# A change to a kernel

A Trainium2 kernel in Tile. Each change is traced through the code before it is run; then its result is given, and at the end why.

## The inputs

From the reference program:

~~~python
D_MODEL = 1024
BATCH = 1
SEQ = 256
DEPTH = 2
N_A_LAYERS = DEPTH // 2
N_B_LAYERS = DEPTH - N_A_LAYERS
D_FF = 4 * D_MODEL
NORM_EPS = 1e-6
CHUNK = 128
SGU_WIDTH = D_MODEL
SGU_GROUPS = 8
SGU_GROUP_DIM = SGU_WIDTH // SGU_GROUPS
N_HEADS = 16
N_KV_HEADS = 4
HEADS_PER_GROUP = N_HEADS // N_KV_HEADS
HEAD_DIM = D_MODEL // N_HEADS
CMP_BLOCK = 32
CMP_STRIDE = 16
CMP_HIDDEN = 4 * HEAD_DIM
SEL_BLOCK = 64
N_SELECT = 16
WINDOW = 512
Q_BLOCK = 16
N_BRANCH = 3
FORCE_SCORE = 1e4
kernel_name = 'yoco_gmlp_nsa_hybrid'
_drawn_inputs = setup_inputs
def setup_inputs(seed: int = 0) -> dict:
    key = jax.random.key(seed)
    ks = jax.random.split(key, 32)
    f32 = jnp.float32
    D = D_MODEL
    n = lambda k, shape, s: jax.random.normal(k, shape, f32) * s
    HD = N_HEADS * HEAD_DIM
    return {
        'x': n(ks[0], (BATCH, SEQ, D), 1.0),
        'c': n(ks[1], (BATCH, D), 1.0),
        'ada_w': n(ks[2], (DEPTH, D, 6 * D), D ** -0.5),
        'ada_b': n(ks[3], (DEPTH, 6 * D), 0.05),
        'norm_g': 1.0 + n(ks[4], (DEPTH, 4, D), 0.1),
        'a_w_in': n(ks[5], (N_A_LAYERS, D, 2 * SGU_WIDTH), D ** -0.5),
        'a_ln_g': 1.0 + n(ks[6], (N_A_LAYERS, SGU_WIDTH), 0.1),
        'a_ln_b': n(ks[7], (N_A_LAYERS, SGU_WIDTH), 0.05),
        'a_w_s': n(ks[8], (N_A_LAYERS, SGU_GROUPS, CHUNK, CHUNK), CHUNK ** -0.5),
        'a_b_s': 1.0 + n(ks[9], (N_A_LAYERS, SGU_GROUPS, CHUNK), 0.1),
        'a_w_out': n(ks[10], (N_A_LAYERS, SGU_WIDTH, D), SGU_WIDTH ** -0.5),
        'kv_ada_w': n(ks[11], (D, 2 * D), D ** -0.5),
        'kv_ada_b': n(ks[12], (2 * D,), 0.05),
        'kv_norm_g': 1.0 + n(ks[13], (D,), 0.1),
        'kv_w': n(ks[14], (D, 2 * N_BRANCH * N_KV_HEADS * HEAD_DIM), D ** -0.5),
        'cmp_pos': n(ks[15], (2, CMP_BLOCK, HEAD_DIM), 0.5),
        'cmp_w1': n(ks[16], (2, CMP_BLOCK * HEAD_DIM, CMP_HIDDEN), (CMP_BLOCK * HEAD_DIM) ** -0.5),
        'cmp_b1': n(ks[17], (2, CMP_HIDDEN), 0.05),
        'cmp_w2': n(ks[18], (2, CMP_HIDDEN, HEAD_DIM), CMP_HIDDEN ** -0.5),
        'cmp_b2': n(ks[19], (2, HEAD_DIM), 0.05),
        'b_w_in': n(ks[20], (N_B_LAYERS, D, HD + N_BRANCH * N_HEADS), D ** -0.5),
        'b_w_out': n(ks[21], (N_B_LAYERS, HD, D), HD ** -0.5),
        'ff_w_in': n(ks[22], (DEPTH, D, D_FF), D ** -0.5),
        'ff_w_out': n(ks[23], (DEPTH, D_FF, D), D_FF ** -0.5),
    }
def setup_inputs(seed=0):
    import zlib
    import numpy as np
    out = dict(_drawn_inputs(seed))
    spreads = {}
    factors = {'a_ln_b': 3.981, 'cmp_b1': 6.759, 'cmp_b2': 3.673}
    for name, (base, spread) in spreads.items():
        noise = np.random.default_rng([zlib.crc32(name.encode()), seed]).standard_normal(out[name].shape)
        drawn = base * np.exp(spread * noise) if base else spread * noise
        out[name] = __import__('jax').numpy.asarray(drawn.astype(out[name].dtype))
    for name, factor in factors.items():
        out[name] = (out[name] * factor).astype(out[name].dtype)
    return out
~~~

## The kernel

This version passes the check below. Parts that the changes do not touch are left out, as marked.

~~~python
from contextlib import ExitStack, contextmanager
import concourse.bass as bass
import concourse.tile as tile
from concourse import mybir
from concourse.masks import make_identity
from concourse._compat import with_exitstack
F32 = mybir.dt.float32
F32R = mybir.dt.float32r
AF = mybir.ActivationFunctionType
ALU = mybir.AluOpType
AX = mybir.AxisListType
PSUM = bass.MemoryType.PSUM
P = 128
D = 1024
KB = D // P
T = 256
FF = 4096
EPS = 1e-6
NEG = -1e30
RING = 7
LAG = (5, 7, 5, 7)
MORE = 5
ADA_PE = {"sh10", "sc10", "g10", "sh20", "g11", "sh21", "sc21"}
HOLD = (7, 2)
HF = 1
HNAMES = ('ff', 'kv')
RA = (8, 1)
LA = (6, 3)
SETUP = ((2, 1), (3, 0), (2, 2))
SHUN = ('kv_0', 'kv_512', 'kv_1024', 'ain')
CB = 1
ALT = {"bout_7"}
INA = ()
RAW = 6
SY = [(0, g, 2) for g in range(4)] + [(1, g, h) for g in range(3) for h in (1, 3)]
OC = 0
MP = ()
MS = 0
PRI = 1000
RATES = (1.5, 0.6, 0.9, 0.3)
@with_exitstack
def trunk(ctx: ExitStack, tc: tile.TileContext, x, c, ada_w, ada_b, norm_g, a_w_in, a_ln_g, a_ln_b,
          a_w_s, a_b_s, a_w_out, kv_ada_w, kv_ada_b, kv_norm_g, kv_w, cmp_pos, cmp_w1, cmp_b1,
          cmp_w2, cmp_b2, b_w_in, b_w_out, ff_w_in, ff_w_out, out):
    nc = tc.nc
    cp = ctx.enter_context(tc.tile_pool(name="cp", bufs=1))
    rawp = ctx.enter_context(tc.tile_pool(name="rawp", bufs=RAW))
    wp = ctx.enter_context(tc.tile_pool(name="wp", bufs=RING))
    hp = ctx.enter_context(tc.tile_pool(name="hp", bufs=2))
    accp = ctx.enter_context(tc.tile_pool(name="accp", bufs=1))
    tp = ctx.enter_context(tc.tile_pool(name="tp", bufs=4))
    rp = ctx.enter_context(tc.tile_pool(name="rp", bufs=3))
    gp = ctx.enter_context(tc.tile_pool(name="gp", bufs=2))
    sp = ctx.enter_context(tc.tile_pool(name="sp", bufs=14))
    psY = ctx.enter_context(tc.tile_pool(name="psY", bufs=4, space=PSUM))
    psA = ctx.enter_context(tc.tile_pool(name="psA", bufs=2, space=PSUM))
    psT = ctx.enter_context(tc.tile_pool(name="psT", bufs=2, space=PSUM))
    def tmp(name, dt=F32, shape=(P, D)):
        return tp.tile(list(shape), dt, tag="tmp", name=name)
    def pt_tile(name, dt=F32):
        return psT.tile([P, 512], dt, tag="t", name=name)
    def y_tile(name):
        return psY.tile([P, 512], F32, tag="y", name=name)
    def half(hf):
        return slice(hf * 512, hf * 512 + 512)
    def blocks(ap):
        return ap.rearrange("p (k q) -> p k q", q=P)
    xs = [cp.tile([P, D], F32, tag=f"x{ck}", name=f"x{ck}") for ck in range(2)]
    rows = tmp("rows", shape=(P, 2, P))
    crow = rp.tile([KB, P], F32, tag="r", name="crow")
    nc.scalar.dma_start(crow, c.rearrange("b (k p) -> (b k) p", p=P))
    ident = cp.tile([P, P], F32, tag="ident", name="ident")
    make_identity(nc, ident)
    identr = cp.tile([P, P], F32R, tag="identr", name="identr")
    nc.vector.tensor_copy(identr, ident)
    ones = cp.tile([P, P], F32, tag="ones", name="ones")
    nc.gpsimd.memset(ones, 1.0)
    mhalf = cp.tile([P, 1], F32, tag="mhalf", name="mhalf")
    nc.gpsimd.memset(mhalf, -0.5)
    sel = cp.tile([P, 2, P], F32, tag="sel", name="sel")
# ... lines 81 to 83 left out
    maskn = cp.tile([P, 2, P], F32R, tag="maskn", name="maskn")
# ... lines 85 to 89 left out
    cval = cp.tile([P, 2, 16], F32, tag="cval", name="cval")
    cneg = cp.tile([P, 2, 16], F32, tag="cneg", name="cneg")
    nc.gpsimd.memset(cval, 1.0)
    nc.gpsimd.memset(cneg, 0.0)
    for t_, fill in ((cval, 0.0), (cneg, NEG)):
        nc.gpsimd.affine_select(out=t_, in_=t_, compare_op=ALU.is_ge, fill=fill, base=-31,
                                pattern=[[P, 2], [-16, 16]], channel_multiplier=1)
    pt = pt_tile("pt_c")
    nc.tensor.transpose(pt[:, 0:KB], crow, ident[:KB, :KB])
    ccol = cp.tile([P, KB], F32, tag="ccol", name="ccol")
    nc.vector.tensor_copy(ccol, pt[:, 0:KB])
    cact = cp.tile([P, KB], F32, tag="cact", name="cact")
    first = nc.scalar.activation(cact, ccol, AF.Exp, scale=-1.0)
    nc.vector.tensor_scalar(cact, cact, 1.0, None, ALU.add)
    nc.vector.reciprocal(cact, cact)
    nc.vector.tensor_tensor(cact, cact, ccol, ALU.mult)
    cact32 = cp.tile([P, KB, 32], F32, tag="cact32", name="cact32")
    nc.vector.tensor_copy(cact32, cact[:, :, None].to_broadcast([P, KB, 32]))
    def behind(ins, prev):
        tc.add_manual_dep(ins.ins, prev.ins.name,
                          mybir.DependencyInfo(mybir.DependencyClass.NoSync, mybir.DependencyReason.DATA),
                          reason="critical chain first")
    def load_rows():
        behind(nc.scalar.dma_start(rows[0:64, 0, :], norm_g.rearrange("l j (k p) -> (l j k) p", p=P)), first)
        behind(nc.scalar.dma_start(rows[64:72, 0, :], kv_norm_g.rearrange("(k p) -> k p", p=P)), first)
        behind(nc.scalar.dma_start(rows[72:80, 0, :], a_b_s.rearrange("l g t -> (l g) t")), first)
        behind(nc.scalar.dma_start(rows[80:112, 0, :], cmp_pos.rearrange("j (o q) d -> (j o) (q d)", q=2)), first)
        behind(nc.scalar.dma_start(rows[0:96, 1, :], ada_b.rearrange("l (k p) -> (l k) p", p=P)), first)
        behind(nc.scalar.dma_start(rows[96:112, 1, :], kv_ada_b.rearrange("(k p) -> k p", p=P)), first)
    cols = cp.tile([P, 112], F32, tag="cols", name="cols")
    bcols = cp.tile([P, 112], F32, tag="bcols", name="bcols")
    def turn_rows():
        pt = pt_tile("pt_rows")
        nc.tensor.transpose(pt[:, 0:112], rows[:112, 0, :], ident[:112, :112])
        nc.tensor.transpose(pt[:, 128:240], rows[:112, 1, :], ident[:112, :112])
        nc.vector.tensor_copy(cols, pt[:, 0:112])
        nc.vector.tensor_copy(bcols, pt[:, 128:240])
    def ngcol(i):
        return cols[:, i * 8:(i + 1) * 8]
    bscol = cols[:, 72:80]
    poscol = cols[:, 80:112]
    modcol = {}
    modrow = {}
    modhalf = {}
    def ada_vec(key, w_ap, b_ap, bcol, kind, ng, on_pe):
        def raw_tile(kb):
            raw = rawp.tile([P, D], F32, tag="raw", name=f"aw_{key}_{kb}")
            nc.sync.dma_start(raw, w_ap[kb * P:(kb + 1) * P, :])
            return raw
        if on_pe:
            pv = y_tile(f"pv_{key}")
            if kind == "row":
                ngq = rp.tile([P, 512], F32, tag="r", name=f"ngq_{key}")
                nc.gpsimd.memset(ngq, 0.0)
                for q in range(2):
                    nc.sync.dma_start(ngq[64 * q:64 * q + 64:32, :], ng.rearrange("(h n) -> h n", h=2))
                br = tmp(f"br_{key}")
                nc.sync.dma_start(br[0:1, :], b_ap)
                for hf in range(2):
                    nc.tensor.matmul(pv[32 * hf:32 * hf + 32, :], ones[0:1, 0:32], br[0:1, half(hf)],
                                     start=True, stop=False)
            for kb in range(KB):
                raw = raw_tile(kb)
                for hf in range(2):
                    q = 32 * (2 * (kb % 2) + hf)
                    nc.tensor.matmul(pv[q:q + 32, :], cact32[:, kb, :], raw[:, half(hf)],
                                     start=(kb == 1 or (kb == 0 and kind != "row")), stop=(kb >= KB - 2))
                yield
            rb = rp.tile([P, 512], F32, tag="r", name=f"rb_{key}")
            if kind == "row":
                nc.vector.tensor_tensor(rb, pv, ngq, ALU.mult)
            else:
                nc.scalar.activation(rb, pv, AF.Copy)
        else:
            acc = accp.tile([P, D], F32, tag="acc", name=f"acc_{key}")
            if kind == "row":
                nc.gpsimd.memset(acc, 0.0)
                nc.sync.dma_start(acc[0:1, :], b_ap)
            for kb in range(KB):
                raw = raw_tile(kb)
                cs = cact[:, kb:kb + 1]
                if kb == 0 and kind != "row":
                    nc.vector.tensor_scalar(acc, raw, cs, None, ALU.mult)
                else:
                    nc.vector.scalar_tensor_tensor(acc, raw, cs, acc, ALU.mult, ALU.add)
                yield
        if kind == "row":
            def finish():
                if not on_pe:
                    ngb = tmp(f"ngb_{key}")
                    nc.sync.dma_start(ngb, ng.partition_broadcast(P))
                g = gp.tile([P, D], F32, tag="g", name=f"g_{key}")
                for hf in range(2):
                    pg = pt_tile(f"pg_{key}_{hf}")
                    if on_pe:
                        nc.tensor.matmul(pg, sel[:, hf, :], rb, start=True, stop=True)
                        nc.scalar.activation(g[:, half(hf)], pg, AF.Copy)
                    else:
                        nc.tensor.matmul(pg, ones, acc[:, half(hf)], start=True, stop=True)
                        nc.vector.tensor_tensor(g[:, half(hf)], pg, ngb[:, half(hf)], ALU.mult)
                return g
            modrow[key] = finish()
        else:
            col = cp.tile([P, KB], F32, tag=f"col_{key}", name=f"col_{key}")
            if on_pe:
                pc = pt_tile(f"pc_{key}")
                for j in range(4):
                    nc.tensor.transpose(pc[:, j * P:(j + 1) * P], rb[:, j * P:(j + 1) * P], ident)
                nc.vector.tensor_reduce(col.rearrange("p (h j) -> p h j", h=2),
                                        pc.rearrange("p (j a h r) -> p h j a r", j=4, a=2, h=2)[:, :, :, :, 0],
                                        AX.X, ALU.add)
            else:
                for hf in range(2):
                    pc = pt_tile(f"pc_{key}_{hf}")
                    for j in range(4):
                        kb = hf * 4 + j
                        nc.tensor.transpose(pc[:, j * P:(j + 1) * P], acc[:, kb * P:(kb + 1) * P], ident)
                    nc.vector.tensor_reduce(col[:, hf * 4:hf * 4 + 4], blocks(pc), AX.X, ALU.add)
            nc.vector.tensor_tensor(col, col, bcols[:, bcol:bcol + 8], ALU.add)
            if ng is not None:
                nc.vector.scalar_tensor_tensor(col, col, 1.0, ng, ALU.add, ALU.mult)
            modcol[key] = col
        yield
    def ada_half(key, w_ap, bcol, ng, hf):
        pv = y_tile(f"pv_{key}_{hf}")
        for s in range(4):
            raw = rawp.tile([P, 2, 512], F32, tag="raw", name=f"aw_{key}_{hf}_{s}")
            nc.sync.dma_start(raw, w_ap[s * 2 * P:(s + 1) * 2 * P, half(hf)].rearrange("(k p) n -> p k n", p=P))
            for j in range(2):
                kb = 2 * s + j
                q = 32 * (kb % 4)
                nc.tensor.matmul(pv[q:q + 32, :], cact32[:, kb, :], raw[:, j, :], start=(kb < 4), stop=(kb >= 4))
            yield
        rb = rp.tile([P, 512], F32, tag="r", name=f"rb_{key}_{hf}")
        nc.scalar.activation(rb, pv, AF.Copy)
        if key not in modhalf:
            modhalf[key] = (cp.tile([P, KB], F32, tag=f"col_{key}", name=f"col_{key}"), set())
        col = modhalf[key][0][:, hf * 4:hf * 4 + 4]
        pc = pt_tile(f"pc_{key}_{hf}")
        for j in range(4):
            nc.tensor.transpose(pc[:, j * P:(j + 1) * P], rb[:, j * P:(j + 1) * P], ident)
        nc.vector.tensor_reduce(col, pc.rearrange("p (j a r) -> p j a r", j=4, a=4)[:, :, :, 0], AX.X, ALU.add)
        nc.vector.tensor_tensor(col, col, bcols[:, bcol + hf * 4:bcol + hf * 4 + 4], ALU.add)
        if ng is not None:
            nc.vector.scalar_tensor_tensor(col, col, 1.0, ng[:, hf * 4:hf * 4 + 4], ALU.add, ALU.mult)
        modhalf[key][1].add(hf)
        modcol[key] = modhalf[key][0]
        yield
    def ada_layer(l, idx, name, kind, ng, on_pe):
        return ada_vec(f"{name}{l}", ada_w[l, :, idx * D:(idx + 1) * D], ada_b[l:l + 1, idx * D:(idx + 1) * D],
                       l * 48 + idx * 8, kind, ng, on_pe)
    bg = [
        ada_half("sh10", ada_w[0, :, 0:D], 0, None, 0),
        ada_half("sc10", ada_w[0, :, D:2 * D], 8, ngcol(0), 0),
        ada_half("sh10", ada_w[0, :, 0:D], 0, None, 1),
        ada_half("sc10", ada_w[0, :, D:2 * D], 8, ngcol(0), 1),
        ada_layer(0, 2, "g1", "row", norm_g[0, 1, :], "g10" in ADA_PE),
        ada_layer(0, 3, "sh2", "col", None, "sh20" in ADA_PE),
        ada_layer(0, 4, "sc2", "col", ngcol(2), "sc20" in ADA_PE),
        ada_layer(0, 5, "g2", "row", norm_g[0, 3, :], "g20" in ADA_PE),
        ada_vec("kvsh", kv_ada_w[:, 0:D], None, 96, "col", None, "kvsh" in ADA_PE),
        ada_vec("kvsc", kv_ada_w[:, D:2 * D], None, 104, "col", ngcol(8), "kvsc" in ADA_PE),
        ada_layer(1, 0, "sh1", "col", None, "sh11" in ADA_PE),
        ada_layer(1, 1, "sc1", "col", ngcol(4), "sc11" in ADA_PE),
        ada_layer(1, 2, "g1", "row", norm_g[1, 1, :], "g11" in ADA_PE),
        ada_layer(1, 3, "sh2", "col", None, "sh21" in ADA_PE),
        ada_layer(1, 4, "sc2", "col", ngcol(6), "sc21" in ADA_PE),
        ada_layer(1, 5, "g2", "row", norm_g[1, 3, :], "g21" in ADA_PE),
    ]
    starts = [0] * 7 + [1] * 5 + [2] * 3 + [3]
    phase = [0]
    def bg_step():
        while bg and starts[-len(bg)] <= phase[0]:
            try:
                next(bg[0])
                return
            except StopIteration:
                bg.pop(0)
    def need(*keys):
        while any(k not in modcol and k not in modrow for k in keys):
            bg_step()
    def need_half(hf, *keys):
        while any(k not in modhalf or hf not in modhalf[k][1] for k in keys):
            bg_step()
    def gate_row(key):
        need(key)
        return modrow[key]
    wcache = {}
    spare = []
    wmore = []
    held = []
    wcount = [0]
    def open_more(i):
        cm = tc.tile_pool(name=f"wp{i}", bufs=MORE)
        wmore.extend([cm.__enter__(), cm])
    def close_more():
        wmore[1].__exit__(None, None, None)
        wmore.clear()
    def weight(key, dst_src):
        if key in wcache:
            return wcache.pop(key)
        raw = rawp.tile([P, D], F32, tag="raw", name=f"w_{key}")
        n = dst_src(raw)
        pool = wp
        if wmore and key.rsplit("_", 1)[0] not in SHUN:
            wcount[0] += 1
            if wcount[0] * MORE % (RING + MORE) < MORE:
                pool = wmore[0]
        if key in ALT:
            hi = accp.tile([P, D], F32R, tag="acc", name=f"wh_{key}")
            lo = rawp.tile([P, D], F32R, tag="raw", name=f"wl_{key}")
        elif spare and key in INA:
            hi = spare[0].tile([P, D], F32R, tag="hi", name=f"wh_{key}", bufs=2)
            lo = spare[0].tile([P, D], F32R, tag="lo", name=f"wl_{key}", bufs=2)
        else:
            hi = pool.tile([P, D], F32R, tag="hi", name=f"wh_{key}")
            lo = pool.tile([P, D], F32R, tag="lo", name=f"wl_{key}")
        i1 = nc.scalar.activation(hi[:, :n], raw[:, :n], AF.Copy)
        i2 = nc.vector.tensor_tensor(lo[:, :n], raw[:, :n], hi[:, :n].bitcast(F32), ALU.subtract)
        if held:
            held[0] -= 1
# ... lines 311 to 316 left out
        return hi, lo
    def w512(key, w_ap, s, n0):
        def load(raw):
            nc.sync.dma_start(raw.rearrange("p (k n) -> p k n", k=2),
                              w_ap[s * 2 * P:(s + 1) * 2 * P, n0:n0 + 512].rearrange("(k p) n -> p k n", p=P))
            return D
        return weight(key, load)
    def w1024(key, w_ap, kb):
        def load(raw):
            nc.sync.dma_start(raw, w_ap[kb * P:(kb + 1) * P, :])
            return D
        return weight(key, load)
    def mm3(ps, hh, hl, wh, wl, start, stop):
        nc.tensor.matmul(ps, hh, wh, start=start, stop=False)
        nc.tensor.matmul(ps, hh, wl, start=False, stop=False)
        nc.tensor.matmul(ps, hl, wh, start=False, stop=stop)
    def split_out(hi, lo, src):
        return (nc.scalar.activation(hi, src, AF.Copy),
                nc.vector.tensor_tensor(lo, src, hi.bitcast(F32), ALU.subtract))
    @contextmanager
    def urgent(on):
        if on and PRI:
            with tc.high_priority(offset=PRI):
                yield
        else:
            yield
    def small(name, n=1):
        return sp.tile([P, 16], F32, tag="small", name=name)[:, :n]
    def rms_rstd(srcs, name):
        v = small(f"ms_{name}", 2)
        for hf in range(2):
            junk = rp.tile([P, 512], F32, tag="r", name=f"junk_{name}_{hf}")
            nc.scalar.activation(junk, srcs[hf], AF.Square, scale=1.0 / 32.0, accum_out=v[:, hf:hf + 1])
        rs = small(f"rs_{name}")
        nc.gpsimd.tensor_scalar(rs, v[:, 0:1], v[:, 1:2], EPS, ALU.add, ALU.add)
        nc.gpsimd.tensor_tensor(rs, rs, mhalf, ALU.pow)
        return rs
    def hpair(name):
        return (hp.tile([P, KB, P], F32R, tag="hh", name=f"hh_{name}"),
                hp.tile([P, KB, P], F32R, tag="hl", name=f"hl_{name}"))
    def modulated(name, parts, sh, sc):
        with urgent(name[-1] == "1"):
            need(sh, sc)
            hh, hl = hpair(name)
            h = tmp(f"h_{name}")
            for hf in range(2):
                for j in range(4):
                    kb = hf * 4 + j
                    nc.vector.tensor_scalar(h[:, kb * P:(kb + 1) * P], parts[hf][:, j * P:(j + 1) * P],
                                            modcol[sc][:, kb:kb + 1], modcol[sh][:, kb:kb + 1], ALU.mult, ALU.add)
                last = split_out(hh[:, hf * 4:hf * 4 + 4, :], hl[:, hf * 4:hf * 4 + 4, :], blocks(h[:, half(hf)]))
                if name[-1] == "0" and hf == HF and name[:2] in HNAMES:
                    held[:] = [HOLD[0], last[0], last[1]]
            return hh, hl
    def normed(ck, name):
        with urgent(name[-1] == "1"):
# ... lines 373 to 376 left out
            for hf in range(2):
                nc.vector.tensor_scalar(xh[:, half(hf)], x_[:, half(hf)], rs, None, ALU.mult)
                pt = pt_tile(f"ptx_{name}_{hf}")
                for j in range(4):
                    kb = hf * 4 + j
# ... lines 382 to 384 left out
    def residual(ck, y, gkey, name):
        with urgent(name[-1] == "1"):
            g = gate_row(gkey)
            t = tmp(f"res_{name}")
            for hf in range(2):
                nc.vector.tensor_tensor(t[:, half(hf)], y[hf], g[:, half(hf)], ALU.mult)
            rs = rms_rstd(y, f"y{name}")
            for hf in range(2):
                q = half(hf)
                nc.vector.scalar_tensor_tensor(xs[ck][:, q], t[:, q], rs, xs[ck][:, q], ALU.mult, ALU.add)
    def proj512(ck, name, w_ap, n0, pair):
        hh, hl = pair
        pa = psA.tile([P, 512], F32, tag="a", name=f"pa_{name}_{n0}_{ck}")
        for s in range(4):
            wh, wl = w512(f"{name}_{n0}_{s}", w_ap, s, n0)
            for j in range(2):
                kb = 2 * s + j
                q = slice(j * 512, j * 512 + 512)
                mm3(pa, hh[:, kb, :], hl[:, kb, :], wh[:, q], wl[:, q], kb == 0, kb == KB - 1)
            yield pa
    def acc1024(y, hh, hl, wh, wl, start, stop):
        for hf in range(2):
            q = slice(hf * 512, hf * 512 + 512)
            mm3(y[hf], hh, hl, wh[:, q], wl[:, q], start, stop)
    def transpose_split(src, hh, hl, name):
        pt = pt_tile(f"pts_{name}")
        for j in range(4):
            nc.tensor.transpose(pt[:, j * P:(j + 1) * P], src[:, j * P:(j + 1) * P], ident)
        split_out(hh, hl, pt.rearrange("p (k q) -> p k q", q=P))
    def feed_forward(ck, l):
        nm = f"ff{l}_{ck}"
        pair = modulated(nm, normed(ck, nm), f"sh2{l}", f"sc2{l}")
        y = [y_tile(f"y_{nm}_{hf}") for hf in range(2)]
        parts = {}
        def stage_in(fb):
            pa = None
            for pa in proj512(ck, f"fi{l}", ff_w_in[l], fb * 512, pair):
                yield
            r = rp.tile([P, 512], F32, tag="r", name=f"r_{nm}_{fb}")
            nc.scalar.activation(r, pa, AF.Relu)
            nc.scalar.activation(r, r, AF.Square)
            hh = rp.tile([P, 4, P], F32R, tag="rh", name=f"rh_{nm}_{fb}", bufs=4)
            hl = rp.tile([P, 4, P], F32R, tag="rl", name=f"rl_{nm}_{fb}", bufs=4)
            transpose_split(r, hh, hl, f"{nm}_{fb}")
            parts[fb] = (hh, hl)
        yield from stage_in(0)
        for fb in range(8):
# ... lines 432 to 434 left out
            for j in range(4):
# ... lines 436 to 438 left out
                yield
        residual(ck, y, f"g2{l}", nm)
    sgu = {}
    def sgu_setup(pool):
        lng = pool.tile([P, D], F32, tag="lng", name="lng", bufs=1)
        lnb = pool.tile([P, D], F32, tag="lnb", name="lnb", bufs=1)
        for dst, src in ((lng, a_ln_g), (lnb, a_ln_b)):
            nc.sync.dma_start(dst, src[0, :].partition_broadcast(P))
            yield
        ws = tmp("ws", shape=(P, 8, P))
        nc.sync.dma_start(ws, a_w_s[0].rearrange("g t s -> t g s"))
        nc.gpsimd.affine_select(out=ws, in_=ws, compare_op=ALU.is_ge, fill=0.0, base=0,
                                pattern=[[0, 8], [-1, P]], channel_multiplier=1)
        wsT = pool.tile([P, 8, P], F32, tag="wsT", name="wsT", bufs=1)
        for hf in range(2):
            pt = pt_tile(f"ptws_{hf}")
            for j in range(4):
                nc.tensor.transpose(pt[:, j * P:(j + 1) * P], ws[:, hf * 4 + j, :], ident)
            nc.vector.tensor_copy(wsT[:, hf * 4:hf * 4 + 4, :], pt.rearrange("p (k q) -> p k q", q=P))
        sgu.update(lng=lng, lnb=lnb, wsT=wsT)
        yield
    xhs = {}
    def first_xh(ck):
        if ck not in xhs:
            x_ = xs[ck]
            nc.sync.dma_start(x_, x[0, ck * P:(ck + 1) * P, :])
            rs = rms_rstd([x_[:, half(0)], x_[:, half(1)]], f"xmix0_{ck}")
            xhs[ck] = tmp(f"xh_mix0_{ck}")
            for hf in range(2):
                nc.vector.tensor_scalar(xhs[ck][:, half(hf)], x_[:, half(hf)], rs, None, ALU.mult)
        return xhs[ck]
    def gmlp(ck, pool):
        nm = f"mix0_{ck}"
        xh = first_xh(ck)
        hh, hl = pair = hpair(nm)
        v = pool.tile([P, D], F32, tag="v", name=f"v_{ck}")
        u = pool.tile([P, D], F32, tag="u", name=f"u_{ck}")
        pas = {}
        for b in (2, 3):
            pas[b] = psA.tile([P, 512], F32, tag="a", name=f"pa_ain_{b}_{ck}") if ck == 0 else y_tile(f"pa_ain_{b}_{ck}")
        for hf in range(2):
            need_half(hf, "sh10", "sc10")
            pt = pt_tile(f"ptx_{nm}_{hf}")
            for j in range(4):
                kb = hf * 4 + j
                nc.tensor.transpose(pt[:, j * P:(j + 1) * P], xh[:, kb * P:(kb + 1) * P], ident)
            h = rp.tile([P, 512], F32, tag="r", name=f"h_{nm}_{hf}")
            for j in range(4):
                kb = hf * 4 + j
                nc.vector.tensor_scalar(h[:, j * P:(j + 1) * P], pt[:, j * P:(j + 1) * P],
                                        modcol["sc10"][:, kb:kb + 1], modcol["sh10"][:, kb:kb + 1], ALU.mult, ALU.add)
            split_out(hh[:, hf * 4:hf * 4 + 4, :], hl[:, hf * 4:hf * 4 + 4, :], blocks(h))
            for b in (2, 3):
                for s in (2 * hf, 2 * hf + 1):
                    wh, wl = w512(f"ain_{b}_{s}", a_w_in[0], s, b * 512)
                    if ck == 0 and (b, s) in SETUP:
                        next(setup, None)
                    for j in range(2):
                        kb = 2 * s + j
                        mm3(pas[b], hh[:, kb, :], hl[:, kb, :], wh[:, half(j)], wl[:, half(j)], kb == 0, kb == KB - 1)
                    yield
                if hf == 1:
                    nc.scalar.activation(v[:, half(b - 2)], pas[b], AF.Gelu_apprx_tanh)
        mix = None
        for b in (3, 0, 1):
            pa = None
            if b < 2:
                for pa in proj512(ck, "ain", a_w_in[0], b * 512, pair):
                    yield
                nc.scalar.activation(u[:, half(b)], pa, AF.Gelu_apprx_tanh)
            if b == 3:
                st = small(f"st_{ck}", 12)
# ... lines 511 to 514 left out
                rs = small(f"rs_ln_{ck}")
                nc.gpsimd.tensor_scalar(rs, mv[:, 1:2], EPS, None, ALU.add)
                nc.gpsimd.tensor_tensor(rs, rs, mhalf, ALU.pow)
                nc.vector.tensor_scalar(v, v, mv[:, 0:1], rs, ALU.subtract, ALU.mult)
                nc.vector.tensor_tensor(v, v, sgu["lng"], ALU.mult)
                nc.vector.tensor_tensor(v, v, sgu["lnb"], ALU.add)
                mix = [y_tile(f"mix_{ck}_{hf}") for hf in range(2)]
                for g in range(8):
                    nc.tensor.matmul(mix[g // 4][:, (g % 4) * P:(g % 4 + 1) * P], sgu["wsT"][:, g, :],
                                     v[:, g * P:(g + 1) * P], start=True, stop=True)
        for g in range(8):
            q = slice(g * P, (g + 1) * P)
            nc.vector.scalar_tensor_tensor(u[:, q], mix[g // 4][:, (g % 4) * P:(g % 4 + 1) * P], bscol[:, g:g + 1], u[:, q], ALU.add, ALU.mult)
        hh, hl = hpair(f"ao_{ck}")
        for hf in range(2):
# ... lines 530 to 532 left out
    def gmlp_out(ck):
        hh, hl = sgu[f"h{ck}"]
        y = [y_tile(f"y_mix0_{ck}_{hf}") for hf in range(2)]
        for kb in range(KB):
            wh, wl = w1024(f"aout_{kb}", a_w_out[0], kb)
            acc1024(y, hh[:, kb, :], hl[:, kb, :], wh, wl, kb == 0, kb == KB - 1)
            yield
        residual(ck, y, "g10", f"mix0_{ck}")
    at = {}
    state = {}
    ends = [False, False]
    def nsa_setup(pool):
        at["kT"] = pool.tile([P, 4, 2, 2, T], F32R, tag="kT", name="kT", bufs=1)
        at["V"] = pool.tile([P, 2, 2, 256], F32, tag="V", name="V", bufs=1)
        at["kT2"] = pool.tile([P, 2, 4, P], F32, tag="kT2", name="kT2", bufs=1)
        at["kc"] = pool.tile([P, 4, 2, 16], F32R, tag="kc2", name="kc2", bufs=1)
        at["gate"] = [pool.tile([P, 16, 3], F32, tag=f"gate{i}", name=f"gate{i}", bufs=1) for i in range(2)]
    def keys_values(ck, pair):
        tok = slice(ck * P, (ck + 1) * P)
        for blk in (0, 1, 2):
# ... lines 553 to 555 left out
            if blk == 0:
                if ck == 0:
                    yield lambda: ends[1]
                    close_more()
                    state["cm"] = tc.tile_pool(name="nsa", bufs=1)
# ... lines 561 to 564 left out
            if blk:
# ... lines 566 to 568 left out
                for dup in range(2):
                    nc.scalar.activation(ke[:, 0, :, dup, :], kp, AF.Copy)
                for dup in range(2):
                    nc.vector.tensor_tensor(ke[:, 1, :, dup, :], kp, ke[:, 0, :, dup, :].bitcast(F32), ALU.subtract)
                nc.scalar.activation(V[:, ck, br, :], pa[:, 256:512], AF.Copy)
                for hl in range(2):
                    pt = pt_tile(f"ptk_{ck}_{br}_{hl}", F32R)
                    for g in range(4):
                        nc.tensor.transpose(pt[:, g * P:(g + 1) * P],
                                            ke[:, hl, g, :, :].rearrange("p a d -> p (a d)"), identr)
                    nc.scalar.activation(kT[:, :, hl, br, tok], blocks(pt), AF.Copy)
            else:
                kd = tmp(f"kd_{ck}", F32, (P, 8, 2, 64))
                kp = pa.rearrange("p (g d) -> p g d", d=64)
                nc.scalar.activation(kd[:, :, 0, :], kp, AF.Copy)
                nc.vector.tensor_copy(kd[:, :, 1, :], kp)
                for j in range(2):
                    pt = pt_tile(f"ptc_{ck}_{j}")
                    for g in range(4):
                        nc.tensor.transpose(pt[:, g * P:(g + 1) * P],
                                            kd[:, j * 4 + g, :, :].rearrange("p a d -> p (a d)"), ident)
                    pv = pt.rearrange("p (g q two) -> p g q two", g=4, two=2)
                    nc.scalar.activation(kT2[0:64, j, :, ck * 64:ck * 64 + 64], pv[0:64, :, :, 0], AF.Copy)
                    nc.vector.tensor_copy(kT2[64:128, j, :, ck * 64:ck * 64 + 64], pv[64:128, :, :, 1])
            if ck == 1 and blk == CB:
                compress(pool)
    def compress(pool):
        kT2 = at["kT2"]
        w2r = pool.tile([P, 2, 2, 64], F32, tag="w2r", name="w2r", bufs=1)
        nc.scalar.dma_start(w2r, cmp_w2.rearrange("j (k p) d -> p j k d", p=P))
        w2k = pool.tile([P, 2, 2, 64], F32, tag="w2k", name="w2k", bufs=1)
        for dup in range(2):
            nc.gpsimd.tensor_copy(w2k[:, :, dup, :], w2r[:, 0, :, :])
        b1 = rp.tile([1, 2, 256], F32, tag="r", name="b1")
        nc.scalar.dma_start(b1, cmp_b1[None, :, :])
        b2c = pool.tile([P, 1], F32, tag="b2c", name="b2c", bufs=1)
        for dup in range(2):
            nc.scalar.dma_start(b2c[dup * 64:dup * 64 + 64, :], cmp_b2[0, :].rearrange("(d o) -> d o", o=1))
        b2r = pool.tile([P, 64], F32, tag="b2r", name="b2r", bufs=1)
        nc.scalar.dma_start(b2r, cmp_b2[1, :].partition_broadcast(P))
        ph = y_tile("ph")
        for oh in range(2):
            blk = []
            for j in range(2):
                bt = rp.tile([P, 8, 4, 15], F32, tag="rl", name=f"blk_{j}_{oh}", bufs=4)
# ... lines 614 to 618 left out
            for q in range(2):
                raws = []
                for j in range(2):
                    raw = rawp.tile([P, 4, 256], F32, tag="raw", name=f"w1_{j}_{oh}_{q}")
# ... lines 623 to 632 left out
        hid = rp.tile([P, 256], F32, tag="r", name="hid")
        for j in range(2):
            nc.scalar.activation(hid[64 * j:64 * j + 60, :], ph[64 * j:64 * j + 60, 0:256], AF.Gelu_apprx_tanh)
        hk = pool.tile([P, 2, 4, 16], F32, tag="hk", name="hk", bufs=1)
        hv = [rp.tile([P, 4, 4, 32], F32, tag="rl", name=f"hv_{k}", bufs=4) for k in range(2)]
# ... lines 638 to 655 left out
        kc = pool.tile([P, 4, 16], F32, tag="kc", name="kc", bufs=1)
        nc.vector.tensor_scalar(kc, pk[:, 0:64].rearrange("p (g c) -> p g c", g=4), b2c, None, ALU.add)
        split_out(at["kc"][:, :, 0, :], at["kc"][:, :, 1, :], kc)
        pv = pt_tile("pv")
# ... lines 660 to 663 left out
        at["vc"] = pool.tile([P, 4, 4, 64], F32, tag="kT2", name="vc", bufs=1)
# ... lines 665 to 670 left out
    def queries(ck, pair, b, pool):
# ... lines 672 to 678 left out
        for gg in range(2):
            qT = pool.tile([P, 4, P], F32R, tag="qT", name=f"qT_{ck}_{b}_{gg}", bufs=4)
# ... lines 681 to 686 left out
    def gates(ck, pair):
        hh, hl = pair
        if "gate" not in wcache:
            raw = rawp.tile([P, D], F32, tag="raw", name="w_gate")
            rv = raw[:, 0:384].rearrange("p (k n) -> p k n", k=KB)
            nc.sync.dma_start(rv, b_w_in[0, :, 1024:1072].rearrange("(k p) n -> p k n", p=P))
            wg = wp.tile([P, KB, 2, 48], F32R, tag="hi", name="wg")
# ... lines 694 to 696 left out
        pa = psA.tile([P, 2, 48], F32, tag="a", name=f"pg_{ck}")
        for kb in range(KB):
# ... lines 699 to 701 left out
        gl = rp.tile([P, 48], F32, tag="r", name=f"gl_{ck}")
# ... lines 703 to 709 left out
    def scores(ck, g, pool):
# ... lines 711 to 714 left out
        pr = [pool.tile([P, 2, nk], F32, tag=f"p{ck}", name=f"p_{ck}_{g}_{h}", bufs=5 - 2 * ck)
              if ck == 0 or h >= 2 else rp.tile([P, 2, nk], F32, tag="rl", name=f"p_{ck}_{g}_{h}", bufs=4)
              for h in range(4)]
        den = small(f"den_{ck}_{g}", 8)
        for h0 in range(0, 4, per):
            sc = (psY.tile([P, per, 2, nk], F32, tag="y", name=f"sc_{ck}_{g}_{h0}") if (ck, g, h0) in SY else
                  psA.tile([P, per, 2, nk], F32, tag="a", name=f"sc_{ck}_{g}_{h0}"))
# ... lines 722 to 736 left out
    def weighted(ck, g, pr, den, oT):
        V = at["V"]
# ... lines 739 to 744 left out
        for br in range(2):
# ... lines 746 to 748 left out
            for kc in range(ck + 1):
# ... lines 750 to 752 left out
                pT = rp.tile([P, 512], F32, tag="rh", name=f"pT_{ck}_{g}_{br}_{kc}", bufs=4)
# ... lines 754 to 758 left out
    def attend_cmp(ck, p2, oT):
        gate = at["gate"][ck][:, 8 * p2:8 * p2 + 8, 0]
        cs = psA.tile([P, 8, 2, 16], F32, tag="a", name=f"cs_{ck}_{p2}")
# ... lines 762 to 766 left out
        nm = f"{ck}_{p2}"
        shp = [P, 8, 16]
        sm = rp.tile(shp, F32, tag="r", name=f"sm_{nm}")
# ... lines 770 to 781 left out
        pc = rp.tile([P, 8, 32], F32, tag="r", name=f"pc_{nm}")
        nc.gpsimd.memset(pc, 0.0)
        nc.vector.tensor_tensor(pc[:, :, 0:16], sm, den[:, :, None].to_broadcast(shp), ALU.mult)
        pt = pt_tile(f"ptcm_{nm}")
# ... lines 786 to 788 left out
        pcT = rp.tile([P, 2, P], F32, tag="rh", name=f"pcT_{nm}", bufs=4)
# ... lines 790 to 794 left out
    def nsa(ck, parts):
        nm = f"mix1_{ck}"
        xT = tmp(f"xT_{nm}")
        for hf in range(2):
# ... lines 799 to 804 left out
        hh = hl = None
        for p2 in range(2):
# ... lines 807 to 814 left out
            if p2 == 0 and OC:
                o0 = tmp(f"o0_{ck}", F32, (P, 512))
                nc.scalar.activation(o0, oT, AF.Copy)
            elif p2 == 0:
                o0 = oT
            else:
                hh, hl = hpair(f"o_{ck}")
                for i, o in enumerate((o0, oT)):
                    split_out(hh[:, 4 * i:4 * i + 4, :], hl[:, 4 * i:4 * i + 4, :], blocks(o))
            yield
        at[f"o{ck}"] = (hh, hl)
    def nsa_out(ck):
        hh, hl = at[f"o{ck}"]
        y = [y_tile(f"y_mix1_{ck}_{hf}") for hf in range(2)]
        for p2 in range(2):
            for h in range(4):
                kb = p2 * 4 + h
                def load(raw):
                    for gp2 in range(2):
                        r0 = ((2 * p2 + gp2) * 4 + h) * 64
                        nc.sync.dma_start(raw[gp2 * 64:gp2 * 64 + 64, :], b_w_out[0, r0:r0 + 64, :])
                    return D
                wh, wl = weight(f"bout_{kb}", load)
                acc1024(y, hh[:, kb, :], hl[:, kb, :], wh, wl, kb == 0, kb == KB - 1)
                yield
        residual(ck, y, "g11", f"mix1_{ck}")
    marks = [None] * 4
    phase1 = [0]
    def next_phase(ck):
        if ck == 0:
            marks[phase[0]] = tc.cur_priority
            phase[0] += 1
        else:
            phase1[0] += 1
    def drive(stages):
        gens = [stages(0), stages(1)]
        done = [False, False]
        pos = [0, 0]
        credit = 0.0
        hold = None
        while not all(done):
            if hold and hold():
                hold = None
            if not done[0] and (done[1] or (pos[0] - pos[1] <= (LAG[phase[0]] if phase[0] or pos[0] > LA[0] else LA[1]) and not hold)):
                ck = 0
            else:
                ck = 1
            mark = marks[phase1[0]] if ck == 1 and phase1[0] in MP else None
            lead = 0 if mark is None else max(0, tc.cur_priority - mark - MS)
            try:
                if lead:
                    with tc.high_priority(offset=lead):
                        r = next(gens[ck])
                else:
                    r = next(gens[ck])
                if callable(r):
                    assert ck == 0
                    hold = r
                    continue
                pos[ck] += 1
            except StopIteration:
                done[ck] = True
            if ck == 0:
                credit += RATES[phase[0]] if phase[0] or pos[0] > RA[0] else RA[1]
                while credit >= 1.0:
                    credit -= 1.0
                    bg_step()
    def chunk(ck):
# ... lines 883 to 900 left out
        yield from nsa_out(ck)
        next_phase(ck)
        yield from feed_forward(ck, 1)
        for hf in range(2):
            nc.sync.dma_start(out[0, ck * P:(ck + 1) * P, half(hf)], xs[ck][:, half(hf)])
        yield
    sgu_cm = tc.tile_pool(name="sgu", bufs=2)
    sgu_pool = sgu_cm.__enter__()
    spare.append(sgu_pool)
    for _ in range(4):
        bg_step()
    load_rows()
    setup = sgu_setup(sgu_pool)
    turn_rows()
    first_xh(0)
    need_half(0, "sh10", "sc10")
    drive(chunk)
    if wmore:
        close_more()
_INS = ['x', 'c', 'ada_w', 'ada_b', 'norm_g', 'a_w_in', 'a_ln_g', 'a_ln_b', 'a_w_s', 'a_b_s', 'a_w_out',
        'kv_ada_w', 'kv_ada_b', 'kv_norm_g', 'kv_w', 'cmp_pos', 'cmp_w1', 'cmp_b1', 'cmp_w2', 'cmp_b2',
        'b_w_in', 'b_w_out', 'ff_w_in', 'ff_w_out']
_OUTS = [((1, 256, 1024), 'float32')]
def kernel(**inputs):
    import numpy as _np
# ... lines 926 to 931 left out
    for name in _INS:
        a = _np.ascontiguousarray(inputs[name])
        arrays[f"in_{name}_dram"] = a
        args.append(nc.dram_tensor(f"in_{name}_dram", a.shape, _mybir.dt.from_np(a.dtype), kind="ExternalInput").ap())
    for i, (shape, dtype) in enumerate(_OUTS):
        dt = _mybir.dt.from_np(_np.dtype(dtype))
        args.append(nc.dram_tensor(f"out_{i}_dram", shape, dt, kind="ExternalOutput").ap())
# ... lines 939 to 943 left out
~~~

## The check

Each version is built for the chip and then run in the instruction-level simulator with its race detector on. The run must end, and the outputs must be finite and agree with the reference within bounds. A version can fail by a data race, a semaphore race, a deadlock, NaN or inf, wrong values, a read of memory that it has not written, or a refusal by the build. The simulator fills memory that was never written with NaN and refuses most reads of bytes that still belong to an earlier tile. Tile gives a tile its slot at its first write; tiles of one tag take their slots in the order in which the code first writes them, while other ready work may be reordered; a deadlock over slots is found when the kernel is built.

## Change 1, to the kernel above

~~~diff
--- before.py
+++ after.py
@@ -25,12 +25,13 @@
 HF = 1
 HNAMES = ('ff', 'kv')
 RA = (8, 1)
-LA = (6, 3)
+LA = (8, 1)
 SETUP = ((2, 1), (3, 0), (2, 2))
 SHUN = ('kv_0', 'kv_512', 'kv_1024', 'ain')
 CB = 1
 ALT = {"bout_7"}
 INA = ()
+NP = 4
 RAW = 6
 SY = [(0, g, 2) for g in range(4)] + [(1, g, h) for g in range(3) for h in (1, 3)]
 OC = 0
@@ -130,7 +131,7 @@
     poscol = cols[:, 80:112]
     modcol = {}
     modrow = {}
-    modhalf = {}
+    modpart = {}
     def ada_vec(key, w_ap, b_ap, bcol, kind, ng, on_pe):
         def raw_tile(kb):
             raw = rawp.tile([P, D], F32, tag="raw", name=f"aw_{key}_{kb}")
@@ -210,39 +211,41 @@
                 nc.vector.scalar_tensor_tensor(col, col, 1.0, ng, ALU.add, ALU.mult)
             modcol[key] = col
         yield
-    def ada_half(key, w_ap, bcol, ng, hf):
-        pv = y_tile(f"pv_{key}_{hf}")
-        for s in range(4):
-            raw = rawp.tile([P, 2, 512], F32, tag="raw", name=f"aw_{key}_{hf}_{s}")
-            nc.sync.dma_start(raw, w_ap[s * 2 * P:(s + 1) * 2 * P, half(hf)].rearrange("(k p) n -> p k n", p=P))
-            for j in range(2):
-                kb = 2 * s + j
+    def ada_part(key, w_ap, bcol, ng, part):
+        W = D // NP
+        n = D // W
+        c0, nb = part * KB // NP, KB // NP
+        pv = y_tile(f"pv_{key}_{part}")
+        for s in range(KB // n):
+            raw = rawp.tile([P, n, W], F32, tag="raw", name=f"aw_{key}_{part}_{s}")
+            nc.sync.dma_start(raw, w_ap[s * n * P:(s + 1) * n * P, part * W:(part + 1) * W]
+                              .rearrange("(k p) n -> p k n", p=P))
+            for j in range(n):
+                kb = n * s + j
                 q = 32 * (kb % 4)
-                nc.tensor.matmul(pv[q:q + 32, :], cact32[:, kb, :], raw[:, j, :], start=(kb < 4), stop=(kb >= 4))
+                nc.tensor.matmul(pv[q:q + 32, 0:W], cact32[:, kb, :], raw[:, j, :], start=(kb < 4), stop=(kb >= 4))
             yield
-        rb = rp.tile([P, 512], F32, tag="r", name=f"rb_{key}_{hf}")
-        nc.scalar.activation(rb, pv, AF.Copy)
-        if key not in modhalf:
-            modhalf[key] = (cp.tile([P, KB], F32, tag=f"col_{key}", name=f"col_{key}"), set())
-        col = modhalf[key][0][:, hf * 4:hf * 4 + 4]
-        pc = pt_tile(f"pc_{key}_{hf}")
-        for j in range(4):
+        rb = rp.tile([P, W], F32, tag="r", name=f"rb_{key}_{part}")
+        nc.scalar.activation(rb, pv[:, 0:W], AF.Copy)
+        if key not in modpart:
+            modpart[key] = (cp.tile([P, KB], F32, tag=f"col_{key}", name=f"col_{key}"), set())
+        col = modpart[key][0][:, c0:c0 + nb]
+        pc = pt_tile(f"pc_{key}_{part}")
+        for j in range(nb):
             nc.tensor.transpose(pc[:, j * P:(j + 1) * P], rb[:, j * P:(j + 1) * P], ident)
-        nc.vector.tensor_reduce(col, pc.rearrange("p (j a r) -> p j a r", j=4, a=4)[:, :, :, 0], AX.X, ALU.add)
-        nc.vector.tensor_tensor(col, col, bcols[:, bcol + hf * 4:bcol + hf * 4 + 4], ALU.add)
+        nc.vector.tensor_reduce(col, pc[:, 0:W].rearrange("p (j a r) -> p j a r", j=nb, a=4)[:, :, :, 0], AX.X, ALU.add)
+        nc.vector.tensor_tensor(col, col, bcols[:, bcol + c0:bcol + c0 + nb], ALU.add)
         if ng is not None:
-            nc.vector.scalar_tensor_tensor(col, col, 1.0, ng[:, hf * 4:hf * 4 + 4], ALU.add, ALU.mult)
-        modhalf[key][1].add(hf)
-        modcol[key] = modhalf[key][0]
+            nc.vector.scalar_tensor_tensor(col, col, 1.0, ng[:, c0:c0 + nb], ALU.add, ALU.mult)
+        modpart[key][1].add(part)
+        modcol[key] = modpart[key][0]
         yield
     def ada_layer(l, idx, name, kind, ng, on_pe):
         return ada_vec(f"{name}{l}", ada_w[l, :, idx * D:(idx + 1) * D], ada_b[l:l + 1, idx * D:(idx + 1) * D],
                        l * 48 + idx * 8, kind, ng, on_pe)
     bg = [
-        ada_half("sh10", ada_w[0, :, 0:D], 0, None, 0),
-        ada_half("sc10", ada_w[0, :, D:2 * D], 8, ngcol(0), 0),
-        ada_half("sh10", ada_w[0, :, 0:D], 0, None, 1),
-        ada_half("sc10", ada_w[0, :, D:2 * D], 8, ngcol(0), 1),
+        *[ada_part(f"{n}10", ada_w[0, :, i * D:(i + 1) * D], 8 * i, g, part)
+          for part in range(NP) for i, (n, g) in enumerate((("sh", None), ("sc", ngcol(0))))],
         ada_layer(0, 2, "g1", "row", norm_g[0, 1, :], "g10" in ADA_PE),
         ada_layer(0, 3, "sh2", "col", None, "sh20" in ADA_PE),
         ada_layer(0, 4, "sc2", "col", ngcol(2), "sc20" in ADA_PE),
@@ -256,7 +259,7 @@
         ada_layer(1, 4, "sc2", "col", ngcol(6), "sc21" in ADA_PE),
         ada_layer(1, 5, "g2", "row", norm_g[1, 3, :], "g21" in ADA_PE),
     ]
-    starts = [0] * 7 + [1] * 5 + [2] * 3 + [3]
+    starts = [0] * (2 * NP + 3) + [1] * 5 + [2] * 3 + [3]
     phase = [0]
     def bg_step():
         while bg and starts[-len(bg)] <= phase[0]:
@@ -268,8 +271,8 @@
     def need(*keys):
         while any(k not in modcol and k not in modrow for k in keys):
             bg_step()
-    def need_half(hf, *keys):
-        while any(k not in modhalf or hf not in modhalf[k][1] for k in keys):
+    def need_part(part, *keys):
+        while any(k not in modpart or part not in modpart[k][1] for k in keys):
             bg_step()
     def gate_row(key):
         need(key)
@@ -476,20 +479,21 @@
         pas = {}
         for b in (2, 3):
             pas[b] = psA.tile([P, 512], F32, tag="a", name=f"pa_ain_{b}_{ck}") if ck == 0 else y_tile(f"pa_ain_{b}_{ck}")
-        for hf in range(2):
-            need_half(hf, "sh10", "sc10")
-            pt = pt_tile(f"ptx_{nm}_{hf}")
-            for j in range(4):
-                kb = hf * 4 + j
+        for part in range(NP):
+            need_part(part, "sh10", "sc10")
+            c0, nb = part * KB // NP, KB // NP
+            pt = pt_tile(f"ptx_{nm}_{part}")
+            for j in range(nb):
+                kb = c0 + j
                 nc.tensor.transpose(pt[:, j * P:(j + 1) * P], xh[:, kb * P:(kb + 1) * P], ident)
-            h = rp.tile([P, 512], F32, tag="r", name=f"h_{nm}_{hf}")
-            for j in range(4):
-                kb = hf * 4 + j
+            h = rp.tile([P, nb * P], F32, tag="r", name=f"h_{nm}_{part}")
+            for j in range(nb):
+                kb = c0 + j
                 nc.vector.tensor_scalar(h[:, j * P:(j + 1) * P], pt[:, j * P:(j + 1) * P],
                                         modcol["sc10"][:, kb:kb + 1], modcol["sh10"][:, kb:kb + 1], ALU.mult, ALU.add)
-            split_out(hh[:, hf * 4:hf * 4 + 4, :], hl[:, hf * 4:hf * 4 + 4, :], blocks(h))
+            split_out(hh[:, c0:c0 + nb, :], hl[:, c0:c0 + nb, :], blocks(h))
             for b in (2, 3):
-                for s in (2 * hf, 2 * hf + 1):
+                for s in range(part * 4 // NP, (part + 1) * 4 // NP):
                     wh, wl = w512(f"ain_{b}_{s}", a_w_in[0], s, b * 512)
                     if ck == 0 and (b, s) in SETUP:
                         next(setup, None)
@@ -497,7 +501,7 @@
                         kb = 2 * s + j
                         mm3(pas[b], hh[:, kb, :], hl[:, kb, :], wh[:, half(j)], wl[:, half(j)], kb == 0, kb == KB - 1)
                     yield
-                if hf == 1:
+                if part == NP - 1:
                     nc.scalar.activation(v[:, half(b - 2)], pas[b], AF.Gelu_apprx_tanh)
         mix = None
         for b in (3, 0, 1):
@@ -907,13 +911,13 @@
     sgu_cm = tc.tile_pool(name="sgu", bufs=2)
     sgu_pool = sgu_cm.__enter__()
     spare.append(sgu_pool)
-    for _ in range(4):
+    for _ in range(4 * 2 // NP):
         bg_step()
     load_rows()
     setup = sgu_setup(sgu_pool)
     turn_rows()
     first_xh(0)
-    need_half(0, "sh10", "sc10")
+    need_part(0, "sh10", "sc10")
     drive(chunk)
     if wmore:
         close_more()
~~~

### Trace

1. Hunks in order.
 - `LA = (6, 3)` becomes `(8, 1)`: the opening lag in `drive`. `NP = 4` is new.
 - `modhalf` becomes `modpart`.
 - `ada_half` becomes `ada_part`: tags `y`, `raw`, `r`, `t`, `col_*`, with width 256.
 - `bg` gets 8 generators in place of 4. `starts` becomes `2 * NP + 3` zeros.
 - `need_half` becomes `need_part`.
 - `gmlp` loops over four parts, touching `t`, `r`, `hh`, `hl` and the weight index `s`. The Gelu now sits at `part == NP - 1`.
 - The prologue takes `4 * 2 // NP` steps and then calls `need_part(0, ...)`.

2. Shapes in `ada_part`. W = 1024 // 4 = 256, n = 4, and there are KB // n = 2 trips.
 - Trip 0 loads rows 0:512 and columns part*256 to part*256+256 into `raw` [128, 4, 256], which is 4 KiB per partition, as before. Trip 1 loads rows 512:1024.
 - Part 3 ends at column 1024, the edge of the slice.
 - `kb = n * s + j` runs 0..3, then 4..7, so every `cact32` block is used once against its own rows.

3. Do the accumulation groups disturb each other in one bank?
 - kb 0..3 have start=True at partitions 0, 32, 64 and 96. kb 4..7 return to those quadrants with start=False.
 - The Trainium skill's PSUM page says that a first matmul clears bits for the bank in the quadrants it writes. kb=1's start therefore leaves quadrant 0 alone.
 - kb=4 adds onto kb=0 over the same columns 0:256. `rb` copies `pv[:, 0:W]`, all 128 partitions written. Columns 256:512 are never read.

4. The reduction. Two transposes fill `pc[:, 0:256]`.
 - The view with j=2, a=4 has r=32, and `[:, :, :, 0]` gives [P, 2, 4], one column per quadrant, reduced to [P, 2].
 - `col` is `[:, c0:c0 + nb]`, with c0 = (part*8)//4 = 0, 2, 4, 6 and nb = 2.
 - Bias columns are `bcol + c0`: for sc10 part 3 that is 14:16, inside 8:16. `ng[:, 6:8]` is in range.
 - Keys and inputs match the old list: i=0 gives sh10 with bcol 0, i=1 gives sc10 with bcol 8 and `ngcol(0)`.

5. Are `bcols` and `cols` read before they are written?
 - The generator's third step reads them. The prologue takes 4*2//4 = 2 steps, exactly sh10 part 0's two trips. `load_rows()` and `turn_rows()` follow, then `need_part(0, ...)` takes the third step.
 - Four prologue steps would have reached that read too early, but the count was scaled.

6. `starts`: 11+5+3+1 = 20, and `bg` holds 8+12 = 20. The first 11 are the eight parts plus g10, sh20 and sc20, as before. All parts belong to phase 0, so `need_part` cannot spin on a gated list.

7. `gmlp` reads.
 - Part p splits hh blocks 2p and 2p+1, and `range(part * 4 // NP, (part + 1) * 4 // NP)` is just s = p, whose matmuls use kb 2p and 2p+1. Part 0 has start at kb=0, part 3 stop at kb=7.
 - `h` is [P, 256] and `blocks(h)` is [P, 2, 128], matching the slice. `pt[:, 0:256]` is written before it is read.
 - pas[2] and pas[3] are separate banks, so interleaving them by part is harmless. For chunk 0 the Gelu of b=2 comes after its s=3 matmul and before b=3, s=3.

8. Setup order. Visits are now (2,0), (3,0), (2,1), (3,1), (2,2), and so on.
 - SETUP hits are (3,0), (2,1) and (2,2): three `next` calls in a new order, but the generator runs lng, lnb, then wsT and `sgu.update` regardless. All are done in part 2, before `sgu["lng"]` is read after part 3.

9. Weight cache. Both chunks visit keys in the same new order. The lag reaches 2 up to pos0 = 8, then at most 6 under LAG[0] = 5, below RING = 7. The caching lines of `weight` are left out.

10. Could the four `y` slots deadlock?
 - By hand: pos0=2, pos1=1, alternating. ck0 part 1 pulls sh10 and sc10 part 1, part 2 and part 3 likewise. At ck0 pos 7 and 8 the credit steps open `pv_g10`.
 - At ck0's ninth advance pos1 is 7. Live are chunk 1's pas[2] and pas[3] and `pv_g10`, then mix_0_0 makes four. mix_0_1 is a fifth.
 - What frees a slot? Chunk 1's pas[2] already has its s=3 matmuls. Only its Gelu into `v_1` remains, and tag `v` has two slots, so that work needs no further `y` slot. It can be issued while mix_0_1 is blocked, since other ready work may be reordered.
 - The old schedule met the same five with more outstanding: pos1 was 3, so chunk 1 still had its second half to run. The new one depends on less later work.

11. Afterwards pos0 runs to 13 with pos1 at 7, the same pair the old lag reaches. Background progress is about two steps behind (2 g10 steps at pos 8 instead of 4). `y` first writes keep the order pv_g10, mix_0, pv_sh20, mix_1. Any shortfall is pulled by `need`. The order of `acc` tiles is unchanged.

12. Smaller rings.
 - Tag `r` (3): `rb` and `h` are short-lived, and `ngq_g10` holds one slot long, leaving two.
 - Tag `t` (2): each `pc` or `ptx` is drained by reads depending only on earlier code.
 - Tag `tmp` (4): xh0, xh1, ws and br_g10 make four at most, `rows` having been released by `turn_rows`.
 - Tag `raw` keeps its size. SBUF does not grow.

13. Unseen lines of `chunk` might name `need_half`. The diff shows no such edit, and no printed line keeps the name.

14. Weighing. Index ranges, flags and generator counts all agree. The riskiest new access is the third `ada_part` step reading `bcols`, closed by `for _ in range(4 * 2 // NP)` ahead of `turn_rows()`. The remaining doubt is slot pressure in `y` under the shifted interleaving, which step 10 finds lighter than before. The forecast is a pass.

Verdict before the run: it passes the check (chance of passing: 89 in 100).

### Result

The version deadlocked.

~~~text
DeadlockException: Deadlock detected!
Tile acc_g20_1162 (needed by I-1163, InstMemset from kernel.py::167) is waiting for a slot of tag 'acc' of pool 'accp' (bufs=1); all of that tag's slots are held by acc_sc20_937.
Tile pc_sc20_0_1106 (needed by I-1107, InstMatmult from kernel.py::207) is waiting for a slot of tag 't' of pool 'psT' (bufs=2); all of that tag's slots are held by ptx_ff0_0_0_1094, ptx_ff0_0_1_1100.
Tile aw_g20_2_1250 (needed by I-1251, InstDMACopy from kernel.py::138) is waiting for a slot of tag 'raw' of pool 'rawp' (bufs=6); all of that tag's slots are held by aw_g20_0_1165, aw_g20_1_1198, w_fi0_0_2_1168, w_fi0_0_3_1186, w_fi0_512_0_1220, w_fi0_512_1_1238.
If the tiles on a line above must be live at the same time, raise bufs= for their tag or give some of them another tag.
  line 943, in kernel: with _tile.TileContext(nc) as tc:
~~~

## Trying a fix

`pc_sc20_0_1106` waits for a `t` slot, and both are held by `ptx_ff0_0_0_1094` and `ptx_ff0_0_1_1100`. In `feed_forward` the argument `normed(ck, nm)` writes both `ptx` tiles before `modulated` calls `need(sh, sc)`. Their readers need `modcol["sc20"]`, whose last step needs `t`. The `acc` and `raw` lines likely follow from that.
`NP = 4` with `ada_part` set it off: eight generators take 24 steps where four took 20, and the last of them are pulled at chunk 0's advance 7 where the old ones were pulled at advance 5, which leaves 2 g10 steps at pos 8 instead of 4. Chunk 0's 24 printed yields before `ff0_0`, if the left-out `chunk` lines add none, bring the old list to 48 steps, past the 47 that end sc20; the new one reaches 26 at pos 8, then 50 of 51.
This repair finishes both vectors before `normed`. Raising `RATES` would only move the count.

~~~diff
--- before.py
+++ after.py
@@ -417,4 +417,5 @@
     def feed_forward(ck, l):
         nm = f"ff{l}_{ck}"
+        need(f"sh2{l}", f"sc2{l}")
         pair = modulated(nm, normed(ck, nm), f"sh2{l}", f"sc2{l}")
         y = [y_tile(f"y_{nm}_{hf}") for hf in range(2)]
~~~

The last sc20 step now takes and drains its `pc` tiles before any `ptx_ff0_0` tile is written, so `acc_sc20` is released for `acc_g20`. The patch adds no tile. After the pull the background list stands at the end of sc20, where the old list stood, so later phases should keep their old order. The left-out calls for `kv` and `mix1` may nest `normed` the same way, and a `y` deadlock could have been hidden; both look less likely than a pass. Chance of passing: 86 in 100.

The patched version passed the check.

The run confirms that finishing both vectors before `normed` removes the deadlock and that no other fault was hidden behind it; the patched version was not run on a chip. The step counts were recounted by hand and hold only if the left-out lines of `gmlp` and `chunk` add no yield before `ff0_0`. The old list is offered 48 steps but takes 47: `g20` belongs to phase 1, so the last offer finds nothing to run. Of the two vectors only sc20 was still unfinished, so this repair had to finish only that one; pulling sh20 as well changes nothing here. The patch cures the fault and gives up no part of the change. That the `kv` and `mix1` calls nest `normed` likewise is a guess at left-out lines; the pass shows that they need no mend in this schedule. No run tested the `LA` hunk alone.

## Why change 1 failed

A step that is pulled on demand must not ask for a slot in a tag when all of the tag's slots are held by tiles whose readers need that step's result. The rule follows from the order of first writes: the pulled tile comes after the tiles that wait for it, so none of them can be released.

Before the change only a count protected these lines. By advance 24 of chunk 0, on the count above, paced steps had already finished sc20, and `need` had nothing left to pull. The `LA` hunk does not enter that count, since only chunk 0 earns credit.

On a chip. The build stops while the instructions are being ordered, so no program exists and nothing reaches a chip.

The trace in hindsight. Step 11 had the decisive number: "Background progress is about two steps behind". It closed with "Any shortfall is pulled by `need`", without asking where that pull stands in the code. The argument order printed in `feed_forward`, `psT` with bufs=2 and the yields of `ada_vec` would have shown it. g10, sh20 and sc20 take 27 steps after the last part; carrying the two-step loss to advance 24 gives 26.

Step 12 made it worse: "each `pc` or `ptx` is drained by reads depending only on earlier code". That is false for `ptx_ff0_0_*`, whose reads need a column produced through a later `t` tile.

Step 14 placed the remaining doubt in tag `y`. The message names no `y` tile, and the patched version passed with the `y` tiles left as the change had them.

To carry over. When a change alters how many steps a paced background generator takes or when they are pulled, recount its progress at each later `need`. Check whether a late pull asks for a slot in a tag already filled by tiles whose readers wait for that pull's result.
